# A change to a kernel

A Trainium2 kernel in raw Bass. Each change is traced through the code before it is run; then its result is given, and at the end why.

## The inputs

From the reference program:

~~~python
D_MODEL = 1024
BATCH = 1
SEQ = 512
DEPTH = 2
N_A_LAYERS = DEPTH // 2
N_B_LAYERS = DEPTH - N_A_LAYERS
EPS = 1e-6
A_HEADS = 8
A_DK = 128
A_DV = 256
A_QK_W = A_HEADS * A_DK
A_V_W = A_HEADS * A_DV
A_CONV_CH = 2 * A_QK_W + A_V_W
A_IN_W = A_CONV_CH + A_V_W + 2 * A_HEADS
CONV_W = 4
CHUNK = 64
B_Q_HEADS = 32
B_KV_HEADS = 4
B_GROUP = B_Q_HEADS // B_KV_HEADS
B_HD = 64
B_W = B_Q_HEADS * B_HD
B_KV_W = B_KV_HEADS * B_HD
WINDOW = 128
BLOCK = 128
N_BUCKETS = 32
MAX_DIST = 128
N_MIXERS = 2
POOL_WINDOWS = (2, 4, 8, 16)
N_POOL_GROUPS = len(POOL_WINDOWS)
POOL_GROUP_DIM = D_MODEL // N_POOL_GROUPS
CONV_KERNEL = 31
D_FF = ((8 * D_MODEL // 3 + 255) // 256) * 256
RMS_EPS = 1e-6
LN_EPS = 1e-5
FFN_RESIDUAL_WEIGHT = 0.5
N_POOL_LAYERS = len(range(0, DEPTH, N_MIXERS))
N_CONV_LAYERS = len(range(1, DEPTH, N_MIXERS))
_drawn_inputs = setup_inputs
def setup_inputs(seed=0):
    out = dict(first_inputs(seed))
    for name, value in second_inputs(seed + 1).items():
        if name != "x":
            out[name + "_2"] = value
    return out
def setup_inputs(seed=0):
    import zlib
    import numpy as np
    out = dict(_drawn_inputs(seed))
    spreads = {}
    factors = {'a_norm': 2.756,
     'a_o_gain': 4.891,
     'kv_norm': 8.0,
     'k_gain': 8.0,
     'b_norm': 8.0,
     'b_q_gain': 8.0,
     'b_sinks': 64.0,
     'pool_b_2': 200.0,
     'conv_b_pw1_2': 200.0,
     'conv_b_dw_2': 200.0,
     'conv_ln_b_2': 200.0,
     'conv_b_pw2_2': 200.0,
     'norm_g_2': 8.0,
     'ffn_w_in_2': 4.272,
     'ffn_w_out_2': 4.262,
     'pool_w_2': 2.956,
     'pool_scale_2': 32.184,
     'conv_w_pw1_2': 35.339,
     'conv_w_dw_2': 35.662,
     'conv_ln_g_2': 64.0,
     'conv_w_pw2_2': 26.998}
    for name, (base, spread) in spreads.items():
        noise = np.random.default_rng([zlib.crc32(name.encode()), seed]).standard_normal(out[name].shape)
        drawn = base * np.exp(spread * noise) if base else spread * noise
        out[name] = __import__('jax').numpy.asarray(drawn.astype(out[name].dtype))
    for name, factor in factors.items():
        out[name] = (out[name] * factor).astype(out[name].dtype)
    return out
~~~

## The kernel

This version passes the check below. Parts that the changes do not touch are left out, as marked.

~~~python
import math
from contextlib import ExitStack
import numpy as np
import concourse.bass as bass
from concourse import mybir
F32 = mybir.dt.float32
F32R = mybir.dt.float32r
ACT = mybir.ActivationFunctionType
ALU = mybir.AluOpType
P = 128
D = 1024
T = 512
KC = D // P
# ... lines 14 to 40 left out
T_B = T_KV + 2
# ... lines 42 to 69 left out
        self.sem, self.names = sem, names
# ... lines 71 to 82 left out
    def before(self, eng, name, i=0):
# ... lines 84 to 107 left out
def build(nc, x, a_norm, a_w_in, a_conv, a_A_log, a_dt_bias, a_o_gain, a_w_out, kv_norm, w_kv,
# ... lines 109 to 112 left out
    with ctx:
        def sb(name, shape, dt=F32, into=ctx):
            return into.enter_context(nc.sbuf_tensor(name, shape, dt))
        def sem(name):
            return ctx.enter_context(nc.semaphore(name))
# ... lines 118 to 127 left out
        ones = sb("ones", [P, P])
# ... lines 129 to 144 left out
        with ExitStack() as s:
            n_sq = sb("n_sq", [P, 2, T], into=s)
            n_sum = sb("n_sum", [P, T], into=s)
# ... lines 148 to 216 left out
            sb("below_out", [P, NORM_COLS], into=s)
            y_tok = sb("y_tok", [P, TC, D], into=s)
        rel_scratch = nc.dram_tensor("rel_scratch", [B_HEADS, 3 * P], F32, kind="Internal").ap()
        rel_band = bass.AP(tensor=rel_scratch.tensor, offset=0, ap=[[3 * P, B_HEADS], [1, P], [1, 2 * P]])
        ps = ctx.enter_context(nc.psum_tensor("ps", [P, 8, T], F32))
        raw_loaded = [sem("raw_loaded0"), sem("raw_loaded1")]
        hi_done = sem("hi_done")
        lo_done = sem("lo_done")
        chunk_done = sem("chunk_done")
        in_free = sem("in_free")
        out_free = sem("out_free")
        pair_ready = sem("pair_ready")
        a_hi_ready = sem("a_hi_ready")
        conv_pad = sem("conv_pad")
        norm_out = sem("norm_out")
        sq_ready, sum_ready, stat_ready = sem("sq_ready"), sem("sum_ready"), sem("stat_ready")
        root_ready, inv_ready, wide_ready, bcast_ready, rstd_ready = (
            sem("root_ready"), sem("inv_ready"), sem("wide_ready"), sem("bcast_ready"), sem("rstd_ready"))
        hf_ready, h_hi_ready, h_ready = sem("hf_ready"), sem("h_hi_ready"), sem("h_ready")
        x_loaded, rows_clear, rows_loaded, small_loaded = (
            sem("x_loaded"), sem("rows_clear"), sem("rows_loaded"), sem("small_loaded"))
        consts, cols_ready, x_ready = sem("consts"), sem("cols_ready"), sem("x_ready")
        setup_pe, rel_ready, rel_stored = sem("setup_pe"), sem("rel_ready"), sem("rel_stored")
        rel_chain = sem("rel_chain")
# ... lines 241 to 246 stand in the diff
            c = PARAMS[name] + k
            return cols[:, c:c + 1]
        def cols256(w, c):
            return w[:, c].rearrange("(k p) n -> p k n", p=P)
        def rows256(w, r):
            return w[r, :].rearrange("(k p) n -> p k n", p=P)
        def load(sp, t, src, i=None, period=0):
            sp.wait_ge(lo_done, at(lambda u: u - 2 + SPLIT_CREDIT + 1, t, i, period))
            n = 1024 if len(src.shape) == 3 and src.shape[1] == 2 else 256
            dst = w_raw[:, t % 2].rearrange("p (k n) -> p k n", n=n)
            sp.dma_start(dst, src).then_inc(raw_loaded[t % 2], 16)
        def round_tile(act, t, i=None, period=0):
            act.wait_ge(raw_loaded[t % 2], at(lambda u: 16 * (u // 2 + 1), t, i, period))
            if t >= 2 or i is not None:
                act.wait_ge(chunk_done, at(lambda u: chunks_before(u - 1) + CHUNK_CREDIT, t, i, period))
            nc.scalar.activation(w_hi[:, t % 2], w_raw[:, t % 2], ACT.Copy).then_inc(hi_done, 1)
        def split_tile(dve, t, i=None, period=0):
            dve.wait_ge(hi_done, at(lambda u: u + 1, t, i, period))
            nc.vector.tensor_tensor(w_lo[:, t % 2], w_raw[:, t % 2], w_hi[:, t % 2].bitcast(F32),
                                    ALU.subtract).then_inc(lo_done, 1)
        def arriving(pe, h_from, wh, wl, banks):
            for k in range(KC):
                pe.wait_ge(h_ready, h_from + k + 1)
                for c in range(2):
                    w, dst = slice(k * 256 + c * P, k * 256 + c * P + P), ps[:, banks[c]]
# ... lines 272 to 283 left out
        def pe_tile(pe, t, i=None, period=0, h_from=None, all_free=False):
# ... lines 285 to 287 left out
            if kind == "I":
# ... lines 289 to 293 left out
                for c in range(2):
                    terms = []
                    for k in range(KC):
                        w = slice(k * 256 + c * P, k * 256 + c * P + P)
                        terms.append((wh[:, w], wl[:, w], h_hi[:, k], h_lo[:, k]))
                    products(ps[:, bank + c], terms).then_inc(chunk_done, 1)
            else:
# ... lines 301 to 305 left out
                for n in range(8):
                    pe.wait_ge(out_free, at(out_before, t, i, period) + (n - 4 + OUT_CREDIT + 1))
                    terms = []
                    for k in range(2):
                        if kind == "O":
                            w = slice(k * D + n * P, k * D + n * P + P)
                            terms.append((wh[:, w], wl[:, w], a_hi[:, buf, k], a_lo[:, buf, k]))
                        else:
                            g = n // 2
                            w = slice((2 * g + k) * 256 + (n % 2) * P, (2 * g + k) * 256 + (n % 2) * P + P)
                            terms.append((wh[:, w], wl[:, w], h_hi[:, 2 * g + k], h_lo[:, 2 * g + k]))
                    products(ps[:, 4 + n % 4], terms).then_inc(chunk_done, 1)
        def add_chunks(dve, t, ns, i=None, period=0, scale=1.0, bias=None):
            for n in ns:
                dve.wait_ge(chunk_done, at(chunks_before, t, i, period) + (n + 1 + CHUNK_CREDIT))
                src = ps[:, 4 + n % 4]
                if bias is not None:
                    ins = nc.vector.scalar_tensor_tensor(xT[:, n], src, col(bias, n), xT[:, n], ALU.add, ALU.add)
                else:
                    ins = nc.vector.scalar_tensor_tensor(xT[:, n], src, scale, xT[:, n], ALU.mult, ALU.add)
# ... lines 326 to 330 left out
        def in_all_free(eng, t, i=None, period=0):
            eng.wait_ge(in_free, at(in_before, t, i, period) + IN_CREDIT)
        def out_all_free(eng, t, i=None, period=0):
            eng.wait_ge(out_free, at(out_before, t, i, period) + OUT_CREDIT)
        def act_squares(act, m, ready, src=None):
            for n in range(KC):
                ready(act, n)
                if n >= 2:
                    act.wait_ge(sum_ready, 7 * m + n - 1)
                elif m and n == 1:
                    act.wait_ge(stat_ready, m)
                elif m:
                    act.wait_ge(sum_ready, 7 * m)
                nc.scalar.activation(n_sq[:, n % 2], (xT if src is None else src)[:, n], ACT.Square).then_inc(sq_ready, 1)
        def pool_sums(pool, m):
            for n in range(KC - 1):
                pool.wait_ge(sq_ready, 8 * m + n + 1)
                if n:
                    pool.wait_ge(sum_ready, 7 * m + n)
                elif m:
                    pool.wait_ge(stat_ready, m)
                if n == 0:
                    ins = nc.gpsimd.tensor_copy(n_sum[:], n_sq[:, 0])
                else:
                    ins = nc.gpsimd.tensor_tensor(n_sum[:], n_sum[:], n_sq[:, n % 2], ALU.add)
# ... lines 356 to 367 stand in the diff
                ins = nc.tensor.matmul(ps[:, 7, c * P:c * P + P], n_rb[:, c * P:c * P + P], ident[:],
                                       start=True, stop=True)
            ins.then_inc(bcast_ready, 1)
        def act_root(act, m, e=0):
            nc.scalar.activation(table_junk[:], eps[:, 0:1], ACT.Sqrt).then_inc(junk_ready, 1)
            act.wait_ge(stat_ready, m + 1)
            if m:
# ... lines 375 to 381 stand in the diff
            nc.vector.reciprocal(tok[:, 4:8], tok[:, 0:4]).then_inc(inv_ready, 1)
            dve.wait_ge(inv_ready, m + 1)
            nc.vector.tensor_copy(n_rb[:].rearrange("p (c q) -> p c q", q=P),
                                  tok[:, 4:8].rearrange("p (c o) -> p c o", o=1).to_broadcast([P, TC, P])
                                  ).then_inc(wide_ready, 1)
            dve.wait_ge(bcast_ready, m + 1)
            if copied:
                nc.vector.tensor_copy(n_rstd[:], ps[:, 7]).then_inc(rstd_ready, 1)
                dve.wait_ge(rstd_ready, COPIED.index(m) + 1)
        def dve_h(dve, m, q, gain, prev_tile=None):
            rstd = n_rstd[:] if m in COPIED else ps[:, 7]
            if prev_tile is not None:
                wait_chunk(dve, prev_tile, 1)
            for n in range(KC + 1):
                if n < KC:
                    if n >= 2:
                        dve.wait_ge(h_ready, 8 * q + n - 1)
                    nc.vector.scalar_tensor_tensor(n_h[:, n % 2], xT[:, n], col(*gain(n)), rstd,
                                                   ALU.mult, ALU.mult).then_inc(hf_ready, 1)
                if n >= 1:
                    dve.wait_ge(h_hi_ready, 8 * q + n)
                    nc.vector.tensor_tensor(h_lo[:, n - 1], n_h[:, (n - 1) % 2],
                                            h_hi[:, n - 1].bitcast(F32), ALU.subtract).then_inc(h_ready, 1)
        def act_h(act, q):
# ... lines 406 to 427 left out
                     + [f"os{a}" for a in heads] + [f"or{a}" for a in heads])
        a_act = Marks(sem("a_act"), [f"sq{c}" for c in range(4)] + ["rq", "rk"]
                      + [f"eg{a}" for a in heads] + [f"d{a}" for a in heads]
                      + [f"Tc{l}{a}" for l in range(LEVELS - 1) for a in heads]
                      + [f"nw{a}" for a in heads] + [f"vn{c}{a}" for c in range(TC) for a in heads]
                      + [f"os{a}{d}" for a in heads for d in range(2)] + [f"or{a}" for a in heads]
                      + [f"z{c}" for c in range(4)])
        a_dve = Marks(sem("a_dve"), [f"gw{a}" for a in heads] + [f"bw{a}" for a in heads]
                      + ["rinv"] + [f"rw{c}" for c in range(4)]
                      + [f"msk{a}" for a in heads] + [f"nrm{c}" for c in range(4)]
                      + [f"{x}{a}" for a in heads for x in ("db", "lt", "qk", "qd", "u0", "u1")]
                      + [f"{x}{a}" for a in heads for x in ("kb", "kd")]
                      + [x for l in lv for x in ([f"P{l}{a}" for a in heads]
                         + ([f"vb{l - 1}{a}" for a in heads] if l < 3 else []) + [f"U{l}{a}" for a in heads])]
                      + [f"S{c}{a}" for c in range(TC - 1) for a in heads]
                      + ["orinv0", "orw0", "orinv1", "orw1"]
                      + [x for a in heads for x in (f"oc{a}", f"og{a}0", f"og{a}1")]
                      + [f"gt{a}{d}" for a in heads for d in range(2)])
        QKV = range(8)
        n_act = Marks(sem("n_act"), [f"silu{c}" for c in QKV])
        n_dve = Marks(sem("n_dve"), [f"cv{c + u}{j}" for c in QKV[::2] for j in range(TAPS) for u in range(2)])
        def a_tile_at(k, i):
            if isinstance(i, int) and i == A_PAIRS - 1 and k >= 6:
                return T_KV - 8 + k, None, 0
# ... lines 452 to 462 stand in the diff
                                          ident[0:16, 0:16])
            gates_pe.done("ab", ins)
        def pe_cumulate(pe):
            gates_dve.wait(pe, "g")
            g = gate["g"][:].rearrange("p c h -> p (c h)")
            gates_pe.done("cum", nc.tensor.matmul(ps[:, 6, 0:32], tri[:], g, start=True, stop=True))
            gates_pe.done("total", nc.tensor.matmul(ps[:, 6, 32:64], ones[:], g, start=True, stop=True))
        def act_gates(act):
            g = gate
            gates_pe.wait(act, "abT")
            gates_act.done("abc", nc.scalar.activation(masked[0:16, 0], ps[0:16, 6], ACT.Copy))
            gates_pe.wait(act, "ab")
            abp = ps[:, 7, 0:64].rearrange("p (c j) -> p c j", j=16)
            gates_act.done("beta", nc.scalar.activation(g["beta"][:], abp[:, :, 0:8], ACT.Sigmoid))
            gates_dve.wait(act, "z")
            gates_act.done("abs", nc.scalar.activation(g["t1"][:], g["t0"][:], ACT.Abs))
            gates_act.wait(act, "abs")
            gates_act.done("exp", nc.scalar.activation(g["t1"][:], g["t1"][:], ACT.Exp, scale=-1.0))
            gates_dve.wait(act, "u")
            gates_act.done("ln", nc.scalar.activation(g["t2"][:], g["u"][:], ACT.Ln))
            act.wait_ge(small_loaded, SMALL)
            gates_act.done("alog", nc.scalar.activation(a_neg[:], a_log[:], ACT.Exp))
        def act_decays(act):
            g = gate
# ... lines 487 to 492 left out
        def dve_gates(dve):
# ... lines 494 to 499 left out
            gates_dve.done("z", v.tensor_tensor(g["t0"][:], abp[:, :, 8:16], wide(a_dt), ALU.add))
# ... lines 501 to 503 left out
            gates_dve.done("u", v.tensor_scalar(g["u"][:], g["t1"][:], 1.0, None, ALU.add))
            gates_dve.wait(dve, "u")
            gates_dve.done("um1", v.tensor_scalar(g["t0"][:], g["u"][:], -1.0, None, ALU.add))
# ... lines 507 to 513 left out
            gates_dve.done("l2", v.tensor_tensor(g["t1"][:], g["t1"][:], g["t2"][:], ALU.add))
            gates_dve.wait(dve, "l2")
            gates_dve.done("sp", v.tensor_tensor(g["t1"][:], g["t1"][:], g["t3"][:], ALU.add))
# ... lines 517 to 519 left out
        def dve_decays(dve):
# ... lines 521 to 526 left out
            gates_dve.done("neg", v.tensor_tensor(g["t3"][:], tot, g["neg_cum"][:], ALU.add))
# ... lines 528 to 533 left out
        def pe_filler(pe, tiles, i=None, period=0, h_from=None):
            def parts():
                for u in tiles:
                    pe.wait_ge(lo_done, at(lambda w: w + 1 + SPLIT_CREDIT, u, i, period))
                    wh, wl = w_hi[:, u % 2], w_lo[:, u % 2]
                    if h_from is not None and u == tiles[0]:
                        pe.wait_ge(in_free, in_before(u) + IN_CREDIT)
                        arriving(pe, h_from, wh, wl, (0, 1))
                        for _ in range(2 * KC):
                            yield
                        continue
                    for c in range(2):
                        pe.wait_ge(in_free, at(in_before, u, i, period) + (c - 1 + IN_CREDIT))
                        for k in range(KC):
                            w, dst = slice(k * 256 + c * P, k * 256 + c * P + P), ps[:, c]
                            nc.tensor.matmul(dst, wh[:, w], h_hi[:, k], start=k == 0, stop=False)
                            nc.tensor.matmul(dst, wh[:, w], h_lo[:, k], start=False, stop=False)
                            ins = nc.tensor.matmul(dst, wl[:, w], h_hi[:, k], start=False, stop=k == KC - 1)
                            if k == KC - 1:
                                ins.then_inc(chunk_done, 1)
                            yield
            left = parts()
            def emit(n=None):
                while n is None or n > 0:
                    if next(left, left) is left:
                        break
                    n = None if n is None else n - 1
            return emit
        def halves(ap, l, u):
            return ap.rearrange("p (n u h) -> p n u h", u=2, h=1 << l)[:, :, u]
# ... lines 564 to 571 stand in the diff
            mm, tr = nc.tensor.matmul, nc.tensor.transpose
            v = lambda t, a, c: t[:, a, c * P:c * P + P]
            pb = lambda b, c: ps[:, b, c * P:c * P + P]
            k0, r, period = a_tile_at(0, i)
            fill = pe_filler(pe, range(k0, k0 + (2 if last_pair(i) else 6)), r, period)
            fill(4)
            out_all_free(pe, *a_tile_at(0, i))
            for c in range(4):
                a_act.wait(pe, f"sq{c}", i)
                for q in range(TC):
                    ins = mm(ps[:, 6, 4 * c + q:4 * c + q + 1], square[:, c, q * P:q * P + P], ones[:, 0:1],
                             start=True, stop=True)
                a_pe.done(f"ss{c}", ins)
            for a in heads:
                a_dve.wait(pe, f"gw{a}", i)
                for c in range(TC):
                    ins = mm(pb(4 + a, c), v(g_wide, a, c), tri[:], start=True, stop=True)
                a_pe.done(f"gb{a}", ins)
            for a in heads:
                a_dve.wait(pe, f"bw{a}", i)
                for c in range(TC):
                    ins = mm(pb(2 + a, c), v(b_wide, a, c), ident[:], start=True, stop=True)
                a_pe.done(f"bb{a}", ins)
            fill(2)
            for c in range(4):
# ... lines 597 to 605 left out
            fill(2)
# ... lines 607 to 616 left out
            fill(2)
# ... lines 618 to 622 left out
            fill(2)
            for l in range(LEVELS):
                if l:
# ... lines 626 to 641 left out
                    fill(3)
# ... lines 643 to 648 left out
                    fill(2)
                if l < LEVELS - 1:
# ... lines 651 to 655 left out
                    fill(2)
# ... lines 657 to 661 left out
            for c in range(TC):
# ... lines 663 to 671 left out
                fill(2)
# ... lines 673 to 686 left out
                fill(2)
            fill(4)
            for a in heads:
                for q in range(TC):
                    for d in range(2):
                        a_act.wait(pe, f"os{a}{d}", i)
                        ins = mm(ps[:, 4, 4 * a + q:4 * a + q + 1], square[:, 2 * a + d, q * P:q * P + P],
                                 ones[:, 0:1], start=d == 0, stop=d == 1)
                a_pe.done(f"os{a}", ins)
            fill(8)
            for a in heads:
                a_dve.wait(pe, f"orw{a}", i)
                a_act.wait(pe, "or1", i)
                for q in range(TC):
                    ins = mm(pb(4 + a, q), square[:, 2 * a, q * P:q * P + P], ident[:], start=True, stop=True)
                a_pe.done(f"or{a}", ins)
            fill()
            for k in (6, 7):
                pe_tile(pe, *a_tile_at(k, i))
        def act_take_q(act, c, i):
            if isinstance(i, int) and i < 0:
                wait_chunk(act, c // 2, c % 2)
            else:
                t, r, period = a_tile_at(2 + c // 2, i)
                wait_chunk(act, t, c % 2, r, period)
            if c >= 2:
                n_dve.wait(act, f"cv{c - 2}{TAPS - 1}", i)
            elif not isinstance(i, int):
                n_dve.before(act, f"cv{c + 6}{TAPS - 1}", i)
            nc.scalar.activation(conv_in[:, c % 2, TAPS - 1:], ps[:, c % 2], ACT.Copy).then_inc(in_free, 1)
        def act_silu(act, c, i):
            n_dve.wait(act, f"cv{c}{TAPS - 1}", i)
            n_act.done(f"silu{c}", nc.scalar.activation(qkv[:, c], qkv[:, c], ACT.Silu))
        def act_a_first(act):
            n_act.begin(act, n_act.n)
            round_tile(act, 1)
            act_gates(act)
            act_take_q(act, 0, -1)
            act_take_q(act, 1, -1)
            act_decays(act)
            round_tile(act, 2)
            act_take_q(act, 2, -1)
            act_take_q(act, 3, -1)
            round_tile(act, 3)
            act_silu(act, 0, -1)
            act_silu(act, 1, -1)
            act_take_q(act, 4, -1)
            act_take_q(act, 5, -1)
            round_tile(act, 4)
            act_silu(act, 2, -1)
            act_silu(act, 3, -1)
            act_take_q(act, 6, -1)
            act_take_q(act, 7, -1)
            for c in range(4, 8):
                act_silu(act, c, -1)
        def act_a(act, i):
            fn = nc.scalar.activation
            last = last_pair(i)
            def take_z(c):
                t, r, period = a_tile_at(c // 2, i)
                wait_chunk(act, t, c % 2, r, period)
                fn(z_gate[:, c], ps[:, c % 2], ACT.Copy).then_inc(in_free, 1)
            def take(c):
                if not last:
                    act_take_q(act, c, i)
            def rounded(k):
# ... lines 753 to 837 left out
            buf = pairs_before(t) % 2
            for d in range(2):
                dve.wait_ge(a_hi_ready, at(lambda u: 2 * pairs_before(u), t, i, period) + (d + 1))
                ins = nc.vector.tensor_tensor(a_lo[:, buf, d], src[:, d], a_hi[:, buf, d].bitcast(F32), ALU.subtract)
            ins.then_inc(pair_ready, 1)
        def dve_tap(dve, c, j, i, n=None):
            v = nc.vector
            if j == 0:
                if n is None:
                    t, r, period = a_tile_at(2 + c // 2, i)
                else:
                    t, r, period = c // 2, None, 0
                dve.wait_ge(in_free, at(in_before, t, r, period) + (2 + IN_CREDIT))
            w = (0, 8)[c == 2] if c < 4 else 16 + c - 4
            step = 2 if c < 4 else 4
            for u in range(2):
                src = conv_in[:, u, j:j + T]
                row = PARAMS["a_conv"] + j * 32 + w + u
                tap = cols[:, row:row + 1] if n is not None else cols[:, bass.ds(i * step + (row + step), 1)]
                dst = qkv[:, c + u]
                if j == 0:
                    ins = v.tensor_scalar(dst, src, tap, None, ALU.mult)
                else:
                    n_dve.wait(dve, f"cv{c + u}{j - 1}", i)
                    ins = v.scalar_tensor_tensor(dst, src, tap, dst, ALU.mult, ALU.add)
# ... lines 863 to 872 stand in the diff
                if c < 4:
                    split_tile(dve, 3 + c // 2)
        def dve_a(dve, i):
            v = nc.vector
            last = last_pair(i)
            def convolved(c):
                if not last:
                    for j in range(TAPS):
                        dve_tap(dve, c, j, i)
            def split(k):
                if not last or k <= 1:
                    split_tile(dve, *a_tile_at(k, i))
                elif k in (2, 3):
                    split_tile(dve, T_KV - 4 + k)
            a_pe.before(dve, "o31", i)
            for name, wide in (("g", g_wide), ("beta", b_wide)):
                for a in heads:
                    a_dve.done(f"{name[0]}w{a}", v.tensor_copy(
                        by_chunk(wide[:, a]), gate_col(name, i, a).to_broadcast([P, TC, P])))
            split(1)
            a_act.wait(dve, "rk", i)
            a_act.wait(dve, "rq", i)
            a_dve.done("rinv", v.reciprocal(tok[:, 0:16], tok[:, 0:16]))
            a_dve.wait(dve, "rinv", i)
# ... lines 897 to 902 left out
            for a in heads:
                a_act.wait(dve, f"eg{a}", i)
                a_dve.done(f"msk{a}", v.tensor_tensor(by_chunk(masked[:, a]), by_chunk(ps[:, 4 + a]), mask4, ALU.add))
# ... lines 906 to 949 left out
            for c in range(TC - 1):
                for a in heads:
# ... lines 952 to 954 left out
                    else:
                        decayed = gate["last"][:, c, bass.ds(i * 2 + a, 1)]
                        ins = v.scalar_tensor_tensor(state[:, a], state[:, a], decayed, ps[:, 4 + a, A_DV:], ALU.mult, ALU.add)
# ... lines 958 to 960 left out
            for a in heads:
                a_act.wait(dve, f"or{a}", i)
                s = slice(4 * a, 4 * a + 4)
# ... lines 964 to 992 left out
            if last:
                split_tile(dve, T_KV)
            else:
                split_tile(dve, 4 + NA, i, NA)
            add_chunks(dve, t + 1, range(0, 8), r, period)
        NB = 2 * len("IIO")
# ... lines 999 to 1007 left out
        b_dve = Marks(sem("b_dve"), [f"{x}{pp}" for pp in range(2) for x in
                      [y for step in ("T0", "T1", "N0", "T2", "N1", "D1", "T3", "N2", "D2", "N3", "D3")
                         for y in {"T": [f"sk{step[1]}", f"add{step[1]}", f"top{step[1]}", f"neg{step[1]}", f"sd{step[1]}"],
# ... lines 1011 to 1070 left out
        def dve_kv(dve):
# ... lines 1072 to 1074 left out
            split_tile(dve, T_KV + 1)
# ... lines 1076 to 1094 left out
            split_tile(dve, T_B)
# ... lines 1096 to 1116 left out
        def pe_b(pe, j, pp):
# ... lines 1118 to 1120 left out
            fill = (lambda n: None) if last else pe_filler(pe, (T_B + 2 + 3 * pp, T_B + 3 + 3 * pp), j, NB)
            def scores(b):
# ... lines 1123 to 1128 left out
                else:
                    b_dve.wait(pe, f"add{b - 1}{pp}", j)
# ... lines 1131 to 1165 left out
            fill(4)
            scores(1)
            fill(4)
            turn(0)
            scores(2)
            fill(4)
# ... lines 1172 to 1174 left out
            fill(4)
# ... lines 1176 to 1179 left out
            fill(3)
# ... lines 1181 to 1183 left out
            fill(2)
            turn(3)
            fill(3)
            values(3)
            fill(8)
            fill(0)
# ... lines 1190 to 1259 left out
        def dve_b(dve, j, pp):
# ... lines 1261 to 1266 left out
            def tops(b):
# ... lines 1268 to 1272 left out
                for hh in range(4):
                    o = (hh // 2) * 256
                    ins = v.tensor_tensor_reduce(
                        out=probs[:, b % 2, hh, 0:w], in0=ps[:, 2 + hh % 2, o:o + w],
                        in1=bias_cur[:, pp, hh, 0:w], scale=1.0, scalar=-3.0e38, op0=ALU.add, op1=ALU.max,
                        accum_out=r["max"][:, hh:hh + 1])
                m(f"add{b}", ins)
                own(f"add{b}")
# ... lines 1281 to 1284 left out
            def norms(b):
                w, r = width(b), {k: x[:, b % 2] for k, x in small.items()}
                b_act.wait(dve, f"se{b}{pp}", j)
                m(f"dn{b}", v.tensor_tensor(r["den"], r["sum"], r["sinke"], ALU.add))
# ... lines 1289 to 1298 left out
            split_tile(dve, t + 1, j, NB)
# ... lines 1300 to 1313 left out
            if not last:
                split_tile(dve, t + 2, j, NB)
# ... lines 1316 to 1323 left out
            if not last:
                split_tile(dve, t + 3, j, NB)
            add_chunks(dve, t_out, range(2, 8), i, NB)
        def pe_b_first(pe):
# ... lines 1328 to 1330 left out
            fill = pe_filler(pe, (T_B, T_B + 1))
            fill(16)
            pe_q_squares(pe, -1, 1)
            fill(16)
# ... lines 1335 to 1345 left out
        def dve_b_first(dve):
            q_dve.begin(dve, 5)
            b_dve.begin(dve)
            split_tile(dve, T_B + 1)
            dve_q_inverse(dve, -1, 1)
            dve_q_scale(dve, -1, 1)
            split_tile(dve, T_B + 2)
# ... lines 1353 to 1412 left out
        def dve_ff(dve, f):
            t = T_FF[f]
            split_tile(dve, t + 1)
            split_tile(dve, t + 2)
            ff_product(dve, f, t, 0)
            ff_pair(dve, f, t)
            with dve.Fori(0, FF_STEPS // 2) as i:
                for r in range(2):
                    u = t + 2 + 3 * r
                    split_tile(dve, u + 1, i, 6)
                    split_tile(dve, u + 2, i, 6)
                    ff_product(dve, f, u, 1 + r, i)
                    add_chunks(dve, u + 2, range(0, 2), i, 6, scale=0.5)
                    split_tile(dve, u + 3, i, 6)
# ... lines 1427 to 1431 left out
            if end + 1 < len(TILES):
                split_tile(dve, end + 1)
# ... lines 1434 to 1455 left out
        def dve_pool(dve, m, q, gain):
# ... lines 1457 to 1464 left out
            for n in range(KC + 1):
                if n < KC:
# ... lines 1467 to 1470 left out
                    for lvl in range(g + 1):
# ... lines 1472 to 1476 left out
                        step(v.tensor_tensor(dst[:, a:b], src[:, a - back:b - back], src[:, a + ahead:b + ahead], ALU.add))
# ... lines 1478 to 1487 left out
            for n in range(8):
                wait_chunk(dve, T_POOL, n)
                step(v.tensor_scalar(pool_y[:, n % 2], ps[:, 4 + n % 4], col("pool_b", n), col("pool_scale", n),
                                     ALU.add, ALU.mult))
                v.tensor_tensor(xT[:, n], xT[:, n], pool_y[:, n % 2], ALU.add).then_inc(out_free, 1)
                if n == 1:
                    split_tile(dve, T_POOL + 1)
# ... lines 1495 to 1513 left out
        def pe_conv(pe, m, q):
# ... lines 1515 to 1523 left out
            for c in range(TC):
                for n in range(KC):
                    ins = nc.tensor.matmul(ps[:, 0, c:c + 1], dw_y[:, n, c * P:c * P + P], ones[:, 0:1],
# ... lines 1527 to 1582 left out
        def dve_glu(dve, base, i=None):
            v, t = nc.vector, T_PW1 + base
            for c in range(2):
# ... lines 1586 to 1591 left out
                v.scalar_tensor_tensor(g[:, :, DW_PAD:DW_PAD + T], src, bias, glu_s[:, c:c + 1], ALU.add,
                                       ALU.mult).then_inc(in_free, 2)
        def dve_taps(dve, i=None, t=None):
# ... lines 1595 to 1598 left out
            if t is not None:
                split_tile(dve, t, i, NC)
# ... lines 1601 to 1603 left out
            for j in range(PE_TAPS, DW):
                if t is not None and j == (PE_TAPS + DW) // 2:
                    split_tile(dve, t + 1, i, NC)
                for c in range(2):
# ... lines 1608 to 1611 left out
                    if j == PE_TAPS:
                        ins = v.tensor_scalar(y, src, tap, pc(PARAMS["dw_b"] + c), ALU.mult, ALU.add)
                    else:
                        done = 2 * (j - PE_TAPS) + c - 1
                        dve.wait_ge(dw_step, before * DW_STEPS + done if i is None else i * DW_STEPS + done)
                        ins = v.scalar_tensor_tensor(y, src, tap, y, ALU.mult, ALU.add)
                    ins.then_inc(dw_step, 1)
        def dve_taps_add(dve, i=None):
            for c in range(2):
# ... lines 1621 to 1625 left out
                nc.vector.tensor_tensor(y, y, ps[:, 4 + c:5 + c, :], ALU.add).then_inc(taps_added, 1)
        def dve_conv(dve, m):
# ... lines 1628 to 1635 left out
            split_tile(dve, T_PW1 + 1)
            split_tile(dve, T_PW1 + 2)
# ... lines 1638 to 1660 left out
            split_tile(dve, T_PW2 + 1)
# ... lines 1662 to 1666 left out
            for s in range(4):
                add_chunks(dve, T_PW2 + s, range(8), bias="pw2_b" if s == 3 else None)
                if s < 3:
                    split_tile(dve, T_PW2 + s + 2)
# ... lines 1671 to 1705 left out
            act.dma_start(param_rows[:, 1], dw[0:P]).then_inc(rows_loaded, 16)
            act.dma_start(param_rows[0:DW_ROWS - P, 2], dw[P:DW_ROWS]).then_inc(rows_loaded, 16)
            for name, v in (("k_gain", k_gain.rearrange("(o d) -> o d", o=1)), ("q_gain", b_q_gain)):
                r = PARAMS[name] % P
                for u in range(2):
                    act.dma_start(param_rows[r:r + 1, 4, u * B_HD:(u + 1) * B_HD], v).then_inc(rows_loaded, 16)
            return n + 6
        ROW_LOADS = 20
        setup_const = sem("setup_const")
        def gp_setup(pool):
            n = 0
            def step(ins):
                nonlocal n
                n += 1
                ins.then_inc(setup_const, 1)
                pool.wait_ge(setup_const, n)
            pool.memset(param_rows[:], 0.0).then_inc(rows_clear, 1)
            step(pool.memset(ident[:], 0.0))
            step(pool.affine_select(out=ident[:], in_=ident[:], compare_op=ALU.not_equal, fill=1.0, base=0,
                                    pattern=[[-1, P]], channel_multiplier=1))
            step(pool.memset(ones[:], 1.0))
            step(pool.memset(half_ones[:], 0.0))
            step(pool.memset(half_ones[0:B_HD, 0:1], 1.0))
            step(pool.memset(half_ones[B_HD:P, 1:2], 1.0))
# ... lines 1730 to 1736 stand in the diff
            step(pool.affine_select(out=flip[:], in_=flip[:], compare_op=ALU.not_equal, fill=1.0, base=-(P - 1),
                                    pattern=[[1, P]], channel_multiplier=1))
            step(pool.memset(causal[:], 0.0))
            step(pool.affine_select(out=causal[:], in_=causal[:], compare_op=ALU.is_ge, fill=MASKED, base=0,
                                    pattern=[[1, P]], channel_multiplier=-1))
            step(pool.memset(level_mask[:], 0.0))
            m = level_mask[:, 0].rearrange("p (n u) -> p n u", u=2)[:, :, 1:2]
            step(pool.affine_select(out=m, in_=m, compare_op=ALU.not_equal, fill=1.0, base=0,
                                    pattern=[[-2, P // 2], [0, 1]], channel_multiplier=1))
            for l in range(1, LEVELS):
                b = 1 << l
                m = level_mask[:, l].rearrange("p (n r) -> p n r", r=2 * b)[:, :, 0:b]
                step(pool.memset(m, 1.0))
                step(pool.affine_select(out=m, in_=m, compare_op=ALU.is_ge, fill=0.0, base=-b,
                                        pattern=[[-2 * b, P // (2 * b)], [0, b]], channel_multiplier=1))
                step(pool.affine_select(out=m, in_=m, compare_op=ALU.is_ge, fill=0.0, base=2 * b - 1,
                                        pattern=[[2 * b, P // (2 * b)], [0, b]], channel_multiplier=-1))
            return n
        FIRST_CONSTS = 3 + 3 + 4
        SETUP_CONSTS = 11 + 4 + 2 + 3 * (LEVELS - 1)
        def gp_relative(pool):
            pool.wait_ge(rel_ready, 1)
            pool.dma_start(rel_scratch, rel_line).then_inc(rel_stored, 16)
            pool.wait_ge(rel_stored, 16)
        def pe_setup(pe):
            pe.sem_inc(chunk_done, CHUNK_CREDIT)
            pe.wait_ge(setup_const, FIRST_CONSTS)
            pe.wait_ge(x_loaded, 16 * TC)
            for k in range(KC):
                if k >= 6:
                    pe.wait_ge(x_ready, k - 5)
                for q in range(TC):
                    ins = nc.tensor.transpose(ps[:, 2 + k % 6, q * P:q * P + P], x_tok[:, q, k * P:k * P + P], ident[:])
                ins.then_inc(setup_pe, 1)
            pe.wait_ge(rows_loaded, 16 * ROW_LOADS)
            for r in range(5):
                ins = nc.tensor.transpose(ps[:, r // 4, (r % 4) * P:(r % 4) * P + P], param_rows[:, r], ident[:])
            ins.then_inc(setup_pe, 1)
        def act_setup(act):
            act.sem_inc(in_free, IN_CREDIT)
            act.wait_ge(small_loaded, SMALL)
            nc.scalar.activation(wab_hi[:], wab_raw[:], ACT.Copy).then_inc(wab_round, 1)
            round_tile(act, 0)
        wab_round, wab_ready = sem("wab_round"), sem("wab_ready")
        def dve_setup(dve):
            v = nc.vector
            dve.sem_inc(lo_done, SPLIT_CREDIT)
            dve.sem_inc(out_free, OUT_CREDIT)
# ... lines 1785 to 1790 stand in the diff
            v.tensor_tensor(wab_lo[:], wab_raw[:], wab_hi[:].bitcast(F32), ALU.subtract).then_inc(wab_ready, 1)
            split_tile(dve, 0)
        def dve_relative(dve):
            v = nc.vector
            dve.wait_ge(small_loaded, SMALL)
            v.transpose(rel_T, rel_in).then_inc(rel_chain, 1)
            v.memset(rel_line, MASKED).then_inc(rel_chain, 1)
            dve.wait_ge(rel_chain, 2)
            for bucket, first, n in bucket_runs():
                o = P - 1 + first
                ins = v.tensor_copy(rel_line[:, o:o + n], rel_T[:, bucket:bucket + 1].to_broadcast([B_HEADS, n]))
                ins.then_inc(rel_chain, 1)
            dve.wait_ge(rel_chain, 2 + len(bucket_runs()))
            dve.sem_inc(rel_ready, 1)
        out_dve = sem("out_dve")
        def dve_output(dve, m):
            v = nc.vector
            for n in range(KC):
                v.scalar_tensor_tensor(dw_y[:, n], xT[:, n], col("final_g", n), n_rstd[:], ALU.mult,
                                       ALU.mult).then_inc(out_dve, 1)
            for q in range(1, TC, 2):
                dve.wait_ge(y_pe, q + 1)
                v.tensor_copy(y_tok[:, q], ps[:, 2 * q:2 * q + 2].rearrange("p k t -> p (k t)")).then_inc(y_ready, 1)
        y_act = sem("y_act")
# ... lines 1815 to 1841 left out
        def _(sp):
            sp_setup(sp)
            wi = a_w_in[0]
            for k, c in enumerate((0, A_QK_W, 2 * A_QK_W, 2 * A_QK_W + 256)):
                load(sp, k, cols256(wi, slice(c, c + 256)))
# ... lines 1847 to 1860 left out
            for k in range(2):
                load(sp, T_KV + k, cols256(w_kv, slice(256 * k, 256 * k + 256)))
            for k, c in enumerate((0, B_W)):
                load(sp, T_B + k, cols256(b_w_in[0], slice(c, c + 256)))
# ... lines 1865 to 1873 left out
            load(sp, T_FF[0] - 1, rows256(b_w_out[0], slice(B_W - 256, B_W)))
            def ff(f):
                t, (l, k) = T_FF[f], FF_W[f]
                w_in, w_out = ffn_w_in[l, k], ffn_w_out[l, k]
                load(sp, t, cols256(w_in, slice(0, 256)))
                load(sp, t + 1, cols256(w_in, slice(FF, FF + 256)))
# ... lines 1880 to 1885 left out
                load(sp, end_of(f), rows256(w_out, slice(FF - 256, FF)))
# ... lines 1887 to 1890 left out
            for c in range(2):
                load(sp, T_PW1 + c, cols256(pw1_w[0], slice(D * c, D * c + 256)))
# ... lines 1893 to 1895 left out
            for s in range(4):
                load(sp, T_PW2 + s, rows256(pw2_w[0], slice(256 * s, 256 * s + 256)))
# ... lines 1898 to 1900 left out
        def _(pool):
            assert gp_setup(pool) == SETUP_CONSTS
            gp_relative(pool)
            pool_sums(pool, 1)
# ... lines 1905 to 1909 left out
            pool_sums(pool, 2)
            assert gp_pool_consts(pool) == POOL_CONSTS
            for m in range(3, 7):
                pool_sums(pool, m)
            gp_taps(pool)
            for m in range(7, 10):
                pool_sums(pool, m)
# ... lines 1917 to 1946 left out
                    act_h(act, q)
            norm(2, 3, T_B_END - 1)
            act_ff(act, 0)
            norm(3, 4, end_of(0))
            round_tile(act, T_POOL + 1)
            norm(4, 5, T_POOL)
            act_ff(act, 1)
            norm(5, 6, end_of(1))
            act_ff(act, 2)
            norm(6, 7, end_of(2))
            ln_act.begin(act)
            act_conv(act, 7)
            norm(8, 8, T_PW2 + 3)
            act_ff(act, 3)
            norm(9, None, end_of(3))
            act_output(act)
        @block.vector
        def _(dve):
            dve_setup(dve)
            dve.wait_ge(cols_ready, 1)
            dve_rstd(dve, 0)
            dve_h(dve, 0, 0, gain_of("a_norm"))
            dve.wait_ge(setup_const, SETUP_CONSTS)
            gates_dve.begin(dve)
# ... lines 1971 to 1977 stand in the diff
            gates_act.wait(dve, "last")
            with dve.Fori(0, A_PAIRS - 1) as i:
                dve_a(dve, i)
            dve_a(dve, A_PAIRS - 1)
            dve_rstd(dve, 1, copied=True)
            dve_h(dve, 1, 1, gain_of("kv_norm"))
            kv_dve.begin(dve)
            dve_kv(dve)
            dve_h(dve, 1, 2, gain_of("b_norm"), prev_tile=T_KV + 1)
            dve_b_first(dve)
            with dve.Fori(0, B_KV - 1) as j:
                for pp in range(2):
                    dve_b(dve, j, pp)
            for pp in range(2):
                dve_b(dve, B_KV - 1, pp)
            dve_rstd(dve, 2)
            dve_h(dve, 2, 3, gain_of("norm_g", 0))
            dve_ff(dve, 0)
            dve_rstd(dve, 3, copied=True)
            dve_pool(dve, 3, 4, gain_of("norm_g", KC))
            dve_rstd(dve, 4)
            dve_h(dve, 4, 5, gain_of("norm_g", 2 * KC))
            dve_ff(dve, 1)
            dve_rstd(dve, 5)
# ... lines 2002 to 2073 left out
~~~

## The check

Each version is built for the chip and then run in the instruction-level simulator with its race detector on. The run must end, and the outputs must be finite and agree with the reference within bounds. A version can fail by a data race, a semaphore race, a deadlock, NaN or inf, wrong values, a read of memory that it has not written, or a refusal by the build. The simulator fills memory that was never written with NaN and refuses most reads of bytes that still belong to an earlier tile. The race detector takes semaphore waits and drains, with what follows from them, as order. Queue order serves between TensorE's matmuls and transposes, except in the row-tile case below; on another engine it does not order a compute instruction's write after an earlier compute instruction's read, whatever the distance. It also counts as data races, when nothing orders them, two engines on one PSUM bank and 32-partition quadrant, reads included; two matmuls from different row tiles of one tiling mode into one bank and quadrant; and two Pool instructions in which different Q7 cores both read or both write the same 16 partitions, the cores being counted from each operand's start partition. A wait on an engine's compute instruction covers its earlier compute instructions. Most reads of SBUF or PSUM bytes last written under another tensor's name are refused, padding included.

## Change 1, to the kernel above

~~~diff
--- before.py
+++ after.py
@@ -241,6 +241,7 @@
         SMALL = 16 * 5
         COPIED = (1, 3, 7, 9)
         junk_ready = sem("junk_ready")
+        total_ready = sem("total_ready")
         bias_loaded = [sem("bias_loaded0"), sem("bias_loaded1")]
         out_stored, y_ready, y_pe = sem("out_stored"), sem("y_ready"), sem("y_pe")
         def col(name, k):
@@ -356,12 +357,9 @@
                 ins.then_inc(sum_ready, 1)
         def pe_stat(pe, m, t):
             out_all_free(pe, t)
-            pe.wait_ge(sq_ready, 8 * m + 8)
-            pe.wait_ge(sum_ready, 7 * m + 7)
+            pe.wait_ge(total_ready, m + 1)
             for c in range(TC):
-                q = slice(c * P, c * P + P)
-                nc.tensor.matmul(ps[:, 6, c:c + 1], n_sum[:, q], ones[:, 0:1], start=True, stop=False)
-                ins = nc.tensor.matmul(ps[:, 6, c:c + 1], n_sq[:, (KC - 1) % 2, q], ones[:, 0:1], start=False, stop=True)
+                ins = nc.tensor.matmul(ps[:, 6, c:c + 1], n_sum[:, c * P:c * P + P], ones[:, 0:1], start=True, stop=True)
             ins.then_inc(stat_ready, 1)
             pe.wait_ge(wide_ready, m + 1)
             for c in range(TC):
@@ -375,7 +373,19 @@
                 act.wait_ge(inv_ready, m)
             nc.scalar.activation(tok[:, 0:4], ps[:, 6, 0:4], ACT.Sqrt, bias=eps[:, e:e + 1],
                                  scale=1.0 / D).then_inc(root_ready, 1)
+        def dve_sum(dve, n):
+            dve.wait_ge(sq_ready, n + 1)
+            if n:
+                dve.wait_ge(sum_ready, n)
+            if n == 0:
+                ins = nc.vector.tensor_copy(n_sum[:], n_sq[:, 0])
+            else:
+                ins = nc.vector.tensor_tensor(n_sum[:], n_sum[:], n_sq[:, n % 2], ALU.add)
+            ins.then_inc(sum_ready, 1)
         def dve_rstd(dve, m, copied=False):
+            dve.wait_ge(sq_ready, 8 * m + 8)
+            dve.wait_ge(sum_ready, 7 * m + 7)
+            nc.vector.tensor_tensor(n_sum[:], n_sum[:], n_sq[:, (KC - 1) % 2], ALU.add).then_inc(total_ready, 1)
             dve.wait_ge(root_ready, m + 1)
             if m:
                 dve.wait_ge(wide_ready, m)
@@ -452,11 +462,12 @@
             return 4 + k, i, NA
         def last_pair(i):
             return isinstance(i, int) and i == A_PAIRS - 1
-        def pe_gates(pe):
+        def pe_gates(pe, fill):
             pe.wait_ge(h_ready, 8)
             pe.wait_ge(small_loaded, SMALL)
             gates_pe.done("abT", products(ps[0:16, 6], [(wab_hi[:, k], wab_lo[:, k], h_hi[:, k], h_lo[:, k])
                                                         for k in range(KC)]))
+            fill(4)
             gates_act.wait(pe, "abc")
             for c in range(TC):
                 ins = nc.tensor.transpose(ps[:, 7, 16 * c:16 * c + 16], masked[0:16, 0, c * P:c * P + P],
@@ -564,8 +575,8 @@
         def pe_a_first(pe):
             n = pe_filler(pe, range(4), h_from=0)
             n(16)
-            pe_gates(pe)
-            n(16)
+            pe_gates(pe, n)
+            n(12)
             pe_cumulate(pe)
             n()
         def pe_a(pe, i):
@@ -863,10 +874,11 @@
                 n_dve.done(f"cv{c + u}{j}", ins)
         def dve_a_first(dve):
             n_dve.begin(dve, n_dve.n)
+            split_tile(dve, 1)
             dve_gates(dve)
-            split_tile(dve, 1)
             dve_decays(dve)
             split_tile(dve, 2)
+            dve.wait_ge(conv_pad, 1)
             for c in QKV[::2]:
                 for j in range(TAPS):
                     dve_tap(dve, c, j, -1, 0)
@@ -1730,7 +1742,6 @@
             for k, e in enumerate((EPS, A_DK * EPS, B_HD * EPS, LN_EPS)):
                 step(pool.memset(eps[:, k:k + 1], e))
             assert n == FIRST_CONSTS
-            pool_sums(pool, 0)
             step(pool.affine_select(out=tri[:], in_=ones[:], compare_op=ALU.is_ge, fill=0.0, base=0,
                                     pattern=[[1, P]], channel_multiplier=-1))
             step(pool.memset(flip[:], 0.0))
@@ -1785,6 +1796,9 @@
             for k in range(KC):
                 dve.wait_ge(setup_pe, k + 1)
                 v.tensor_copy(xT[:, k], ps[:, 2 + k % 6]).then_inc(x_ready, 1)
+                if k >= 2:
+                    dve_sum(dve, k - 2)
+            dve_sum(dve, KC - 2)
             dve.wait_ge(setup_pe, KC + 1)
             v.tensor_copy(cols[:], ps[:, 0:2].rearrange("p k t -> p (k t)")[:, 0:5 * P]).then_inc(cols_ready, 1)
             dve.wait_ge(wab_round, 1)
@@ -1971,7 +1985,6 @@
             a_dve.begin(dve)
             dve.wait_ge(h_ready, KC)
             nc.vector.memset(conv_in[:, :, 0:TAPS - 1], 0.0).then_inc(conv_pad, 1)
-            dve.wait_ge(conv_pad, 1)
             dve_a_first(dve)
             dve_relative(dve)
             gates_dve.wait(dve, "be")
~~~

### Trace

1. Hunks in order.
- New semaphore `total_ready`.
- `pe_stat`: waits on `sq_ready`/`sum_ready` become `total_ready` m+1. One matmul per c into bank 6 replaces two.
- New `dve_sum` (n_sum, n_sq, `sum_ready`). `dve_rstd` gains a final in-place add into n_sum that increments `total_ready`.
- `pe_gates(pe, fill)`: `fill(4)` between the "abT" products (bank 6) and the wait on "abc".
- `pe_a_first`: passes `n`; the following `n(16)` becomes `n(12)`.
- `dve_a_first`: `split_tile(dve, 1)` moves ahead of `dve_gates`; the `conv_pad` wait moves in before the taps.
- `gp_setup`: `pool_sums(pool, 0)` removed.
- `dve_setup`: `dve_sum(0..6)` interleaved with the xT copies.
- Vector block: `conv_pad` wait removed from its old place.

2. `pe_stat`, first trip m=0. Does bank 6 still have its old reader ordered before the new write? Setup transpose k=4 put x into bank 2+4=6, and DVE copied it out at k=4. `total_ready` comes from a later DVE instruction, and a wait on it covers earlier DVE work. For later m, DVE's own waits on `sq_ready` 8m+8 and `sum_ready` 7m+7 precede the add, so what PE used to wait for arrives through DVE. Each column is its own start/stop group, so nothing accumulates across a flag. Ordered.

3. The added `nc.vector.tensor_tensor(n_sum[:], n_sum[:], n_sq[:, (KC - 1) % 2], ALU.add)`. All SBUF, same start partition, F32: legal. Its writers: n_sum by pool (or DVE for m=0) through `sum_ready` 7m+7, and n_sq[1] by ACT square 7 through `sq_ready` 8m+8. Who overwrites afterwards? ACT square n=1 of the next norm has `act.wait_ge(stat_ready, m)`; the pool's n=0 copy has the same wait. Both follow PE's matmul, which follows `total_ready`. For m=0, 1 and 9 the arithmetic is identical.

4. Can the new DVE waits in `dve_rstd` block for ever? DVE already waited there for `root_ready` m+1, which needs `stat_ready`, which needed all squares and sums. The new waits ask for nothing more. The call for m=7 is in left-out lines and is not judged.

5. `dve_sum` in `dve_setup`, by hand.
- k=2: copy, then `dve_sum(0)` waits `sq_ready` 1; ACT square 0 needs chunk 0 only.
- k=3: sum 1 waits `sq_ready` 2.
- k=4: sum 2 waits `sq_ready` 3; square 2 needs `sum_ready` 1, present.
- k=7: sum 5 waits `sq_ready` 6; square 5 needs `sum_ready` 4, and 5 are done.
- Afterwards sum 6 waits `sq_ready` 7; square 6 needs 5, and 6 are done. Square 7 needs 6, present.
PE transposes k=6 and 7 need `x_ready` 1 and 2. ACT's `act_setup` before it waits only on loads: `round_tile(act, 0)` has t<2, and load 0 is admitted by the credit on `lo_done`. In-place adds wait on `sum_ready` n. The chain advances, given that ACT's left-out lines go straight to the squares.

6. `sum_ready` now has two incrementers, DVE for m=0 and Pool after. Could a wait be met by either? Pool's first increment sits behind `sq_ready` 9 and `stat_ready` 1, both after DVE's seven. No mixing.

7. Removing `pool_sums(pool, 0)`: the constants after it simply come earlier. `tri` reads `ones`, whose memset was stepped on `setup_const`. `FIRST_CONSTS` and `SETUP_CONSTS` count steps only, unchanged.

8. `conv_pad`: the memset writes columns 0..TAPS-2, ACT writes from TAPS-1 on, and the first tap follows the moved wait on the same engine. Covered.

9. `fill(4)` in `pe_gates`. State of the generator: `range(4)`, `h_from=0`. `n(16)` runs `arriving` for tile 0 into banks 0 and 1, then takes its 2*KC = 16 yields. The next `next` therefore enters u=1. First line there: `pe.wait_ge(lo_done, ... w + 1 + SPLIT_CREDIT)`, which needs tile 1 split. `split_tile(dve, 1)` now precedes `dve_gates`, and `round_tile(act, 1)` precedes `act_gates`, so this wait is met.

10. Second wait of u=1, c=0: `pe.wait_ge(in_free, at(in_before, u, i, period) + (c - 1 + IN_CREDIT))`. What value is that? The definition of `in_before` is left out, but its printed uses fix it. The tap of tile t waits `in_before + (2 + IN_CREDIT)` for both chunks of t to be taken, and tile 0 has two chunks, so in_before(0)=0 and in_before(1)=2. The value is 2 + 0 - 1 + IN_CREDIT = IN_CREDIT + 1. `act.sem_inc(in_free, IN_CREDIT)` supplies the baseline only, so one take of tile 0 is needed. That is natural: bank 0 still holds tile 0's chunk 0.

11. Who gives that increment? `act_take_q(act, 0, -1)`, ending in `.then_inc(in_free, 1)`. In `act_a_first` the order is `round_tile(act, 1)`, `act_gates(act)`, `act_take_q(act, 0, -1)`. Inside `act_gates`: after "abc" comes `gates_pe.wait(act, "ab")`, before beta. "ab" is set in `pe_gates` by the transposes into bank 7, which PE issues after `fill(4)`.

So PE stands at in_free ≥ IN_CREDIT+1 inside `fill(4)`; ACT stands at "ab"; DVE is in `dve_gates`, whose "z" reads `abp`, the same product of PE. The other printed incrementers, `take_z` and `dve_glu`, come much later. Could the fill take fewer parts? No: 4 parts all lie in u=1, c=0, and the wait stands before the first. In the old order the fill came after "ab", so ACT could pass its gates and take the bank.

12. The moved split supplied tile 1's `lo_done`, but bank 0's release stayed behind the gates. The cycle PE → ACT → PE holds on every schedule. No race or unwritten read was found before that point; norm 0 orders cleanly. The forecast is that the run stops early in the first A stage, with PE waiting on `in_free` and ACT on the "ab" mark.

Verdict before the run: it deadlocks (chance of passing: 4 in 100).

### Result

The version deadlocked.

~~~text
DeadlockException: Deadlock detected!
simulate(): machine quiescent with 52 timeline(s) still parked — deadlock:
  core 0 I-1001: parked on SemWait { wait: SyncWait { sync_type: semaphore, id: 142, ant_name: Some("gates_pe"), wait_mode: sem_ge_imm, wait_value: Some(6), wait_reg: None }, receive_overhead_ns: 8 }
  core 0 I-13442: parked on SemWait { wait: SyncWait { sync_type: semaphore, id: 103, ant_name: Some("lo_done"), wait_mode: sem_ge_reg, wait_value: None, wait_reg: Some("SP_tmp_71") }, receive_overhead_ns: 0 }
  core 0 I-2983: parked on SemWait { wait: SyncWait { sync_type: semaphore, id: 141, ant_name: Some("gates_act"), wait_mode: sem_ge_imm, wait_value: Some(11), wait_reg: None }, receive_overhead_ns: 11 }
[cut]
~~~

## Trying a fix

Step 11 found it. `gates_pe` at 6 is likely the wait on "ab"; `gates_act` at 11 is likely DVE's wait behind it, and `lo_done` stalls downstream. `fill(4)` needs one take first; `act_take_q(act, 0, -1)` needs only tile 0's product, so it can precede `act_gates`.

~~~diff
--- before.py
+++ after.py
@@ -732,6 +732,6 @@
             n_act.begin(act, n_act.n)
             round_tile(act, 1)
+            act_take_q(act, 0, -1)
             act_gates(act)
-            act_take_q(act, 0, -1)
             act_take_q(act, 1, -1)
             act_decays(act)
~~~

Bank 0 is released before ACT waits on "ab", so the four parts of tile 1 can run; the next parts still come after "ab", and bank 1 still waits for take 1. The earlier write of `conv_in` could meet an older user of shared bytes, but its chunk follows `h_ready` 8 through PE, which orders the norm's users. It is disjoint from the `conv_pad` columns. A fault hidden behind the deadlock remains possible. Chance of passing: 82 in 100.

The patched version passed the check.

The pass confirms that one take ahead of `act_gates(act)` opens the wait inside `fill(4)`; it does not confirm the try's readings of 6 and 11, which rest on left-out lines (the patched version was not run on a chip). The patch cures the cycle and keeps every hunk. It gives up only starting ACT's gate work before the first take. Placing `fill(4)` after "ab" would also break the cycle, but would take back the change's placing of filler between the "abT" products and the wait on "abc".

## Why change 1 failed

The rule that decides the case comes from the code's own waits: a producer may not wait, ahead of its result, for a release that its consumer issues only after receiving that result. A chip would hang too: the Trainium skill's page on debugging hangs names unsatisfiable semaphore waits as a cause (not run). Before the change, "ab" preceded the second `n(16)`, which protected the same lines.

The trace in hindsight. Steps 9 to 11 decided it, and they hold. Step 10 inferred `in_before(1)` = 2 from printed uses, since its definition is left out. Step 11's reading of where DVE stands rests on partly left-out lines of `dve_gates`; the cycle between PE and ACT does not need it. Step 4 left the m=7 call open, and step 5 assumed that ACT reaches its squares through left-out lines. The patched version keeps the new norm sums, so its pass settles both under this check. No second fault showed.

To carry over. When filler matmuls are moved ahead of an engine's own result, count the filler's yields to find which bank-release wait it now meets, and check that the releasing engine does not first wait, directly or through another engine, for that same result.
